# A change to a kernel

A Trainium2 kernel in Tile for eight cores. Each change is traced through the code before it is run; then its result is given, and at the end why.

## The inputs

From the reference program:

~~~python
D_MODEL = 2048
BATCH = 1
SEQ = 256
DEPTH = 1
MIX_W = D_MODEL // 2
DIFF_HEADS = 8
DIFF_HEAD_DIM = MIX_W // DIFF_HEADS // 2
DIFF_V_DIM = 2 * DIFF_HEAD_DIM
CONV_CH = MIX_W
CONV_WIDTH = 31
RET_HEADS = 8
RET_HEAD_DIM = MIX_W // RET_HEADS
N_BRANCH = 3
XATTN_HEADS = 4
XATTN_HEAD_DIM = D_MODEL // XATTN_HEADS
MEM_TOKENS = 256
FFN_HIDDEN = -(-8 * D_MODEL // (3 * 256)) * 256
ROPE_THETA = 10000.0
Q_BLOCK = 128
RET_CHUNK = 128
EPS = 1e-6
NEG_INF = -1e30
IN_SPLITS = [MIX_W, MIX_W, MIX_W,
             2 * CONV_CH,
             MIX_W, MIX_W, MIX_W, MIX_W,
             N_BRANCH * D_MODEL]
IN_COLS = sum(IN_SPLITS)
kernel_name = "hybrid_diffattn_conformer_retention_block"
_drawn_inputs = setup_float32
def setup_float32(seed: int = 0) -> dict:
    key = jax.random.key(0)
    ks = jax.random.split(key, 24)
    f32 = jnp.float32
    def nrm(k, shape, fan_in):
        return jax.random.normal(k, shape, f32) * fan_in ** -0.5
    def gain(k, shape):
        return 1.0 + 0.02 * jax.random.normal(k, shape, f32)
    return {
        "x": jax.random.normal(ks[0], (BATCH, SEQ, D_MODEL), f32),
        "mem": jax.random.normal(ks[1], (BATCH, MEM_TOKENS, D_MODEL), f32),
        "norm_mix": gain(ks[2], (DEPTH, D_MODEL)),
        "w_in": nrm(ks[3], (DEPTH, D_MODEL, IN_COLS), D_MODEL),
        "diff_lambda": 0.1 * jax.random.normal(ks[4], (DEPTH, 4, DIFF_HEAD_DIM), f32),
        "diff_subln": gain(ks[5], (DEPTH, DIFF_V_DIM)),
        "conv_w": nrm(ks[6], (DEPTH, CONV_WIDTH, CONV_CH), CONV_WIDTH),
        "conv_b": 0.02 * jax.random.normal(ks[7], (DEPTH, CONV_CH), f32),
        "conv_ln_g": gain(ks[8], (DEPTH, CONV_CH)),
        "conv_ln_b": 0.02 * jax.random.normal(ks[9], (DEPTH, CONV_CH), f32),
        "ret_gn_g": gain(ks[10], (DEPTH, MIX_W)),
        "w_branch": nrm(ks[11], (DEPTH, N_BRANCH, MIX_W, D_MODEL), MIX_W),
        "w_out": nrm(ks[12], (DEPTH, D_MODEL, D_MODEL), D_MODEL),
        "norm_xattn": gain(ks[13], (DEPTH, D_MODEL)),
        "norm_mem": gain(ks[14], (DEPTH, D_MODEL)),
        "xattn_wq": nrm(ks[15], (DEPTH, D_MODEL, D_MODEL), D_MODEL),
        "xattn_wkv": nrm(ks[16], (DEPTH, D_MODEL, 2 * D_MODEL), D_MODEL),
        "xattn_wo": nrm(ks[17], (DEPTH, D_MODEL, D_MODEL), D_MODEL),
        "norm_ffn": gain(ks[18], (DEPTH, D_MODEL)),
        "ffn_w13": nrm(ks[19], (DEPTH, D_MODEL, 2 * FFN_HIDDEN), D_MODEL),
        "ffn_w2": nrm(ks[20], (DEPTH, FFN_HIDDEN, D_MODEL), FFN_HIDDEN),
        "norm_final": gain(ks[21], (D_MODEL,)),
    }
def setup_float32(seed=0):
    import zlib
    import numpy as np
    out = dict(_drawn_inputs(seed))
    spreads = {}
    factors = {'norm_mix': 2.689,
     'diff_lambda': 8.0,
     'diff_subln': 5.912,
     'conv_b': 4.267,
     'conv_ln_g': 8.0,
     'conv_ln_b': 8.0,
     'ret_gn_g': 8.0,
     'norm_xattn': 8.0,
     'norm_mem': 8.0,
     'norm_ffn': 12.021,
     'norm_final': 7.615}
    for name, (base, spread) in spreads.items():
        noise = np.random.default_rng([zlib.crc32(name.encode()), seed]).standard_normal(out[name].shape)
        drawn = base * np.exp(spread * noise) if base else spread * noise
        out[name] = __import__('jax').numpy.asarray(drawn.astype(out[name].dtype))
    for name, factor in factors.items():
        out[name] = (out[name] * factor).astype(out[name].dtype)
    return out
def setup_inputs():
    return {k: jnp.asarray(v).astype(jnp.bfloat16) for k, v in setup_float32(0).items()}
~~~

## The kernel

This version passes the check below. Parts that the changes do not touch are left out, as marked.

~~~python
import math
import numpy as np
import ml_dtypes
import concourse.bass as bass
import concourse.tile as tile
from concourse import mybir
from concourse.replica_groups import get_cc_xor_peer_info
BF = mybir.dt.bfloat16
HF = mybir.dt.float16
F32 = mybir.dt.float32
ALU = mybir.AluOpType
ACTF = mybir.ActivationFunctionType
AX = mybir.AxisListType
GROUPS = [list(range(8))]
CORES = ("core_a", "core_b", "hbm")
EPS = 1e-6
HID = 704
def input_shard_spec():
    return {
        "x": (None, None, CORES),
        "mem": (None, None, CORES),
        "norm_mem": (None, CORES),
# ... lines 23 to 35 left out
def _tables():
    def bf(a):
        return np.asarray(a, np.float32).astype(ml_dtypes.bfloat16)
    ident = np.eye(128, dtype=np.float32)
    def rot(half, blocks):
        p = np.zeros((128, 128), np.float32)
        size = 2 * half
        for b in range(blocks):
            for i in range(half):
                p[b * size + i + half, b * size + i] = -1.0
                p[b * size + i, b * size + i + half] = 1.0
        return p
    mask = np.where(np.arange(128)[None, :] <= np.arange(128)[:, None], 0.0, -1e30)
    t = np.arange(256, dtype=np.float32)
    dinv = (10000.0 ** (-np.arange(0, 64, 2, dtype=np.float32) / 64)).astype(np.float32)
    rinv = (1.0 / (10000.0 ** np.linspace(0.0, 1.0, 64, dtype=np.float32))).astype(np.float32)
    dang = (t[:, None] * dinv[None, :]).astype(np.float32).T
    rang = (t[:, None] * rinv[None, :]).astype(np.float32).T
# ... lines 54 to 58 left out
    trig = np.concatenate([cosd, sind, cosr, sinr], 1).astype(np.float16)
    lg = np.log1p(-np.exp2(-5.0 - np.arange(8, dtype=np.float64)))
    i = np.arange(128)[None, :]
    j = np.arange(128)[:, None]
# ... lines 63 to 68 left out
def kernel(tc, ins, outs):
# ... lines 70 to 79 left out
    own_sp, pair_sp = pid % 2, pid // 2
    own_pe, peer_pe = pid_pe % 2, (pid_pe + 1) % 2
    own_dve = pid_dve % 2
    x = ins["x"]
    mem = ins["mem"]
    w_in = ins["w_in"]
    OFF = {'wca': 0, 'wcb': 4096, 'wrq': 8192, 'wrk': 12288, 'wtk': 16384, 'wdq': 28672, 'wdk': 32768, 'wg0': 36864, 'wg1': 45056, 'wg2': 53248, 'w13': 0, 'aa0': 45056, 'wkv': 61440, 'wo': 45056, 'gfin': 69632, 'aT0': 73728, 'aT1': 75264, 'wb': 77824, 'aa1': 77824, 'xr': 114944, 'rbs': 124160, 'ms': 139520, 'mn': 140544, 'mpay': 141568, 'sjunk': 142592, 'sjunk2': 143104, 'xpay': 123136, 'mr': 90112, 'x1a0': 98304, 'x1a1': 102528, 'diag': 98560, 'oa0': 106752, 'oa1': 110848, 'xT': 106752, 'o0': 106752, 'o1': 110848, 'wq': 114944, 'wout': 131328, 'w2': 114944, 'both0': 137472, 'cabS': 143616, 'cabR': 144640, 'rqkS': 145664, 'rqkR': 146688, 'dqkS': 147712, 'dqkR': 148736, 'tkS': 149760, 'tkR': 162304, 'both1': 138496, 'yall': 139520, 'x2a0': 139520, 'x2a1': 143744, 'mga0': 151808, 'mga1': 156032, 'cst': 151808, 'csta': 153856, 'fa0': 151808, 'fa1': 156032, 'tabs': 160256, 'packed': 164352, 'x10': 164352, 'x11': 165376, 'mgd0': 166400, 'rgs': 167168, 'yc': 168192, 'u': 169216, 'rq_o': 169792, 'rk_o': 170304, 'dq_o': 170816, 'dk_o': 171328, 'x20': 167168, 'x21': 168192, 'x2h0': 169216, 'x2h1': 169728, 'x2l0': 170240, 'x2l1': 170752, 'oT0': 171264, 'x1p0': 57344, 'x1p1': 57888, 'x2p0': 58432, 'x2p1': 58976, 'fp0': 59520, 'fp1': 60064, 'fact0': 90112, 'fth00': 98560, 'fth01': 99968, 'fact1': 94336, 'fth10': 101376, 'fth11': 102784, 'cmu': 155904, 'kh': 160256, 'vh': 162304, 'wsrc': 151808}
    from contextlib import ExitStack
    with ExitStack() as st:
        P_ = st.enter_context(tc.tile_pool(name="main", bufs=1))
        BIG = st.enter_context(tc.tile_pool(name="big", bufs=1))
        class P:
            @staticmethod
            def tile(shape, dtype, name):
                if name in OFF:
                    return BIG.tile(shape, dtype, name=name, offset=OFF[name])
                return P_.tile(shape, dtype, name=name)
        st.enter_context(tc.manual_schedule(engines={mybir.EngineType.PE, mybir.EngineType.Pool, mybir.EngineType.DVE, mybir.EngineType.Activation}))
        WK = st.enter_context(tc.tile_pool(name="wk", bufs=2))
        nhalf = P.tile([128, 4], F32, name="nhalf")
        nc.gpsimd.memset(nhalf[:], -0.5)
        def rsq(dst, src):
            nc.gpsimd.tensor_tensor(dst, src, nhalf[0:src.shape[0], 0:src.shape[1]], op=ALU.pow)
        PS = st.enter_context(tc.tile_pool(name="ps", bufs=1, space=bass.MemoryType.PSUM))
        def psA(shape, name, dtype=F32):
            return PS.tile(shape, dtype, name=name, tag="A", bufs=4)
        def psB(shape, name, dtype=F32):
            return PS.tile(shape, dtype, name=name, tag="B", bufs=2)
        def psC(shape, name, dtype=F32):
            return PS.tile(shape, dtype, name=name, tag="C", bufs=2)
        loads = []
        depth = [3]
        def load(dst, src, hold=None):
            d = nc.sync.dma_start(out=dst, in_=src)
            if hold is not None:
                tc.add_manual_dep(
# ... lines 116 to 119 left out
            if len(loads) >= depth[0]:
                tc.add_manual_dep(
# ... lines 122 to 124 left out
                )
            loads.append(d)
            return d
        ident = P.tile([128, 128], BF, name="ident")
        nc.scalar.dma_start(out=ident[:], in_=ident_d[:, :])
        xs = P.tile([128, 2, 256], BF, name="xs")
        nc.sync.dma_start(out=xs[:], in_=x[0, :, :].rearrange("(t p) c -> p t c", p=128))
        ms = P.tile([128, 2, 256], BF, name="ms")
        nc.sync.dma_start(out=ms[:], in_=mem[0, :, :].rearrange("(t p) c -> p t c", p=128))
        gv = P.tile([18, 128], BF, name="gv")
        nc.scalar.dma_start(out=gv[0:16, :], in_=ins["norm_mix"][0, :].rearrange("(k p) -> k p", p=128))
        nc.scalar.dma_start(out=gv[16:18, :], in_=ins["norm_mem"][0, :].rearrange("(k p) -> k p", p=128))
        def halfload(dst, col0, hold=None):
            load(dst, w_in[0, bass.ds(own_sp * 1024, 1024), bass.ds(pair_sp * 256 + col0, 256)].rearrange("(k p) c -> p k c", p=128), hold)
        wca = P.tile([128, 8, 256], BF, name="wca"); halfload(wca[:], 3072)
        wg = {}
        def gload(b):
            w_ = P.tile([128, 16, 256], BF, name=f"wg{b}")
            for hh in range(2):
                row = own_sp * 1024 if hh == 0 else (1 - own_sp) * 1024
                load(w_[:, hh * 8:hh * 8 + 8, :],
                     w_in[0, bass.ds(row, 1024), bass.ds(pid * 256 + 9216 + b * 2048, 256)].rearrange("(k p) c -> p k c", p=128))
            wg[b] = w_
        class Exchange:
            def __init__(self, outs, stream):
                self.ctx = tc.collective(replica_groups=GROUPS, shared_outs=outs, sems=len(outs), stream=stream)
                self.cc = self.ctx.__enter__()
            def gather(self, i, dst, src):
                inc = self.cc.remote_dma_broadcast_einops(dst, src, remote_sem=self.cc.sems[i], repeat="R p f -> S p R f")
                self.cc.wait_inc(self.cc.sems[i], inc, acquire=[dst])
            def swap(self, i, dst):
                for arm in tc.SwitchCoreId([mybir.EngineType.Pool], n=128):
                    par = arm.logical % 2
                    peer = get_cc_xor_peer_info(arm.logical, 1)
                    self.cc.remote_dma(dst[:, par], dst[:, par], remote_sem=self.cc.sems[i], pid=peer.peer_pid,
                                       routing_id=peer.peer_routing_id, dma_engine_mask=peer.peer_dma_mask)
                    self.cc.wait_inc(self.cc.sems[i], bin(peer.peer_dma_mask).count("1"), acquire=[dst[:, 1 - par]])
            def pair(self, i, dst, mine):
                for arm in tc.SwitchCoreId([mybir.EngineType.Pool], n=128):
                    peer = get_cc_xor_peer_info(arm.logical, 1)
                    self.cc.remote_dma(dst, mine, remote_sem=self.cc.sems[i], pid=peer.peer_pid,
                                       routing_id=peer.peer_routing_id, dma_engine_mask=peer.peer_dma_mask)
                    self.cc.wait_inc(self.cc.sems[i], bin(peer.peer_dma_mask).count("1"), acquire=[dst])
            def close(self):
                self.ctx.__exit__(None, None, None)
        ident16 = P.tile([128, 128], HF, name="ident16")
        identf = P.tile([128, 128], F32, name="identf")
        wsrc = P.tile([128, 256], HF, name="wsrc")
        nc.vector.memset(wsrc[:], 0.0)
        def warm(n, name, src=None):
            src = dec if src is None else src
            p = psC([128, 256], name)
            for i in range(n):
                nc.tensor.matmul(p[:], lhsT=src[:, 0:128], rhs=src[:], start=True, stop=True)
        sts = [P.tile([128, 2], F32, name=f"st{i}") for i in range(2)]
        sta = [P.tile([128, 8, 2], F32, name=f"sta{i}") for i in range(2)]
        xr = P.tile([128, 8, 2, 256], BF, name="xr")
        mr = P.tile([128, 8, 2, 256], HF, name="mr")
        x0 = Exchange([sta[0][:], xr[:], sta[1][:]], "g")
        nc.gpsimd.tensor_copy(identf[:], ident[:])
        warm(14, "warm0", wsrc)
        gcol = P.tile([128, 18], F32, name="gcol")
        def columns(src, name, dtype, idn):
            p = psA([128, 2, 256], f"{name}_tp", dtype)
            for t in range(2):
                for c in range(2):
                    nc.tensor.transpose(p[:, c, t * 128:(t + 1) * 128], src[:, t, c * 128:(c + 1) * 128], idn[:])
            return p
        def gained(p, g0, name, dtype):
            pay = P.tile([128, 2, 256], dtype, name=f"{name}pay")
            for c in range(2):
                d = nc.vector.tensor_scalar(pay[:, c, :], p[:, c, :], gcol[:, g0 + c:g0 + c + 1], None, op0=ALU.mult)
            return pay, d
        sjunk = P.tile([128, 256], BF, name="sjunk")
        sjunk2 = P.tile([128, 256], BF, name="sjunk2")
        def squares_act(src, i, t):
            nc.scalar.activation(sjunk[:], src[:, t, :], ACTF.Square, scale=2048 ** -0.5, accum_out=sts[i][:, t:t + 1])
        def rstd(i):
            r = P.tile([128, 2], F32, name=f"rstd{i}")
            nc.vector.tensor_reduce(r[:], sta[i][:].rearrange("p r f -> p f r"), axis=AX.X, op=ALU.add)
            nc.vector.tensor_scalar(r[:], r[:], EPS, None, op0=ALU.add)
            rsq(r[:], r[:])
            return r
        def spread(r, name):
            p = psB([128, 256], name)
            for t in range(2):
                nc.tensor.matmul(p[:, t * 128:(t + 1) * 128], lhsT=r[:, t:t + 1].broadcast_to([128, 128]), rhs=identf[:], start=True, stop=True)
            return p
        squares_act(xs, 0, 0)
        nc.vector.scalar_tensor_tensor(sjunk2[:], in0=xs[:, 1, :], scalar=1.0 / 2048, in1=xs[:, 1, :], op0=ALU.mult, op1=ALU.mult, accum_out=sts[0][:, 1:2])
        x0.gather(0, sta[0][:], sts[0][:])
        px_ = columns(xs, "x", BF, ident)
        xpay = P.tile([128, 2, 256], BF, name="xpay")
        xpay_done = nc.vector.tensor_copy(xpay[:], px_[:])
        x0.gather(1, xr[:].rearrange("p r a b -> p r (a b)"), xpay[:].rearrange("p a b -> p (a b)"))
        squares_act(ms, 1, 0)
        squares_act(ms, 1, 1)
        x0.gather(2, sta[1][:], sts[1][:])
        pt = psC([128, 18], "pt_g", BF)
        nc.tensor.transpose(pt[:], gv[:], ident[0:18, 0:18])
        nc.vector.tensor_copy(gcol[:, 0:8], pt[:, bass.ds(own_dve * 8, 8)])
        nc.vector.tensor_copy(gcol[:, 8:16], pt[:, bass.ds((1 - own_dve) * 8, 8)])
        nc.vector.tensor_copy(gcol[:, 16:18], pt[:, 16:18])
        xres = P.tile([128, 2, 256], F32, name="xres")
        nc.scalar.copy(xres[:], px_[:])
        warm(16, "warm1", wsrc)
        rx = rstd(0)
        rbx = spread(rx, "rbx")
        rbs = P.tile([128, 256], F32, name="rbs")
        nc.scalar.copy(rbs[:], rbx[:])
        xT = P.tile([128, 16, 256], HF, name="xT")
        def scale_x(hh, ks):
            for k in ks:
                row = own_dve * 8 if hh == 0 else (1 - own_dve) * 8
                nc.vector.scalar_tensor_tensor(xT[:, hh * 8 + k, :], in0=xr[:].rearrange("p r a b -> p (r a) b")[:, bass.ds(row + k, 1), :].rearrange("p o b -> p (o b)"),
                                               scalar=gcol[:, hh * 8 + k:hh * 8 + k + 1], in1=rbs[:], op0=ALU.mult, op1=ALU.mult)
        scale_x(0, range(8))
        nc.gpsimd.tensor_copy(ident16[:], ident[:])
        x0.close()
        wcb = P.tile([128, 8, 256], BF, name="wcb"); halfload(wcb[:], 4096, xpay_done)
        depth[0] = 2
        wrq = P.tile([128, 8, 256], BF, name="wrq"); halfload(wrq[:], 5120)
        sv = P.tile([32, 128], BF, name="sv")
        nc.sync.dma_start(out=sv[0:31, :], in_=ins["conv_w"][0, :, :])
        nc.sync.dma_start(out=sv[31:32, :], in_=ins["conv_b"][:, :])
        packed = P.tile([128, 384], BF, name="packed")
        nc.sync.dma_start(out=packed[:], in_=packed_d[:, :])
        rotd, rotr, mask = packed[:, 0:128], packed[:, 128:256], packed[:, 256:384]
        wrk = P.tile([128, 8, 256], BF, name="wrk"); halfload(wrk[:], 6144)
        wtk = P.tile([128, 8, 3, 256], BF, name="wtk")
        for i, col in enumerate((7168, 8192, 2048)):
            halfload(wtk[:, :, i, :], col)
        tabs = P.tile([128, 4, 256], HF, name="tabs")
        nc.sync.dma_start(out=tabs[:].rearrange("p a b -> p (a b)"), in_=trig_d[:, :])
        dec = P.tile([128, 256], HF, name="dec")
        nc.sync.dma_start(out=dec[:], in_=dec_d[bass.ds(pid * 128, 128), :])
        dl = P.tile([128, 4, 64], BF, name="dl")
        nc.sync.dma_start(
# ... lines 263 to 265 left out
        sw = P.tile([8, 128], BF, name="sw")
        for r0, src in enumerate(("conv_ln_g", "conv_ln_b", "ret_gn_g", "diff_subln")):
            nc.sync.dma_start(out=sw[r0:r0 + 1, :], in_=ins[src][:, :])
        nc.sync.dma_start(out=sw[4:6, :], in_=ins["norm_xattn"][0, :].rearrange("(k p) -> k p", p=128))
        nc.sync.dma_start(out=sw[6:8, :], in_=ins["norm_ffn"][0, :].rearrange("(k p) -> k p", p=128))
        depth[0] = 2
        wdq = P.tile([128, 8, 256], BF, name="wdq"); halfload(wdq[:], 0)
        wdk = P.tile([128, 8, 256], BF, name="wdk"); halfload(wdk[:], 1024)
        for b in (2, 0, 1):
            gload(b)
        def kparts(dst, src, pieces=2):
            ks = 16 // pieces
            return [(dst[:, hh * ks:(hh + 1) * ks, :],
                     src[hh * ks * 128:(hh + 1) * ks * 128, :].rearrange("(k p) c -> p k c", p=128)) for hh in range(pieces)]
        def kload(dst, src, pieces=2):
            for a in kparts(dst, src, pieces):
                load(*a)
        wb = P.tile([128, 3, 8, 256], BF, name="wb")
        for b in (2, 0, 1):
            load(wb[:, b], ins["w_branch"][0, b, :, :].rearrange("(k p) c -> p k c", p=128))
        wkv = P.tile([128, 16, 512], BF, name="wkv")
        def kvload(s_):
            for hh in range(2):
                load(wkv[:, hh * 8:hh * 8 + 8, s_ * 256:(s_ + 1) * 256],
                     ins["xattn_wkv"][0, hh * 1024:(hh + 1) * 1024, bass.ds(pid * 256 + s_ * 2048, 256)].rearrange("(k p) c -> p k c", p=128))
        depth[0] = 2
        kvload(0)
        wout = P.tile([128, 16, 256], BF, name="wout"); kload(wout[:], ins["w_out"][0, :, :])
        kvload(1)
        wq = P.tile([128, 16, 512], BF, name="wq"); kload(wq[:], ins["xattn_wq"][0, :, :], 4)
        def xk(k):
            return xT[:, k, :]
        def half_mm(w_, who, name):
            p = psA([128, 256], name)
            for k in range(8):
                nc.tensor.matmul(p[:], lhsT=w_[:, k, bass.ds(who * 128, 128)], rhs=xk(k), start=k == 0, stop=k == 7)
            return p
        def half_pair(ws, who, name):
            ps = [psA([128, 256], f"{name}{c}") for c in range(len(ws))]
            for k in range(8):
                for p, w_ in zip(ps, ws):
                    nc.tensor.matmul(p[:], lhsT=w_[:, k, bass.ds(who * 128, 128)], rhs=xk(k), start=k == 0, stop=k == 7)
            return ps
        def give(i, ws, name):
            S = P.tile([128, 2, 256], HF, name=f"{name}S")
            ps = half_pair(ws, peer_pe, f"p{name}g")
            for c, p in enumerate(ps):
                nc.scalar.copy(S[:, c, :], p[:])
            px.pair(i, recv[name][:].rearrange("p a b -> p (a b)"), S[:].rearrange("p a b -> p (a b)"))
        def keep(ws, name):
            return [half_mm(w_, own_pe, f"p{name}{c}k") for c, w_ in enumerate(ws)]
        def rope_raw(p, other, name):
            raw = WK.tile([128, 256], HF, name=f"{name}_raw", tag="b", bufs=5)
            nc.vector.tensor_tensor(raw[:], p[:], other, op=ALU.add)
            return raw
        def rope_rot(raw, rotm, ti, name, scale=1.0):
            pr_ = psC([128, 256], f"{name}_rot")
            nc.tensor.matmul(pr_[:], lhsT=rotm, rhs=raw[:], start=True, stop=True)
            t1 = WK.tile([128, 256], F32, name=f"{name}_t1", tag="f", bufs=8)
            nc.vector.scalar_tensor_tensor(t1[:], in0=raw[:], scalar=scale, in1=tabs[:, ti, :], op0=ALU.mult, op1=ALU.mult)
            return pr_, t1
        def rope_fin(pr_, t1, ti, name, scale=1.0):
            t2 = WK.tile([128, 256], F32, name=f"{name}_t2", tag="f", bufs=8)
            nc.vector.scalar_tensor_tensor(t2[:], in0=pr_[:], scalar=scale, in1=tabs[:, ti + 1, :], op0=ALU.mult, op1=ALU.mult)
            o = P.tile([128, 256], HF, name=f"{name}_o")
            nc.vector.tensor_tensor(o[:], t1[:], t2[:], op=ALU.add)
            return o
        recv = {n: P.tile([128, 2, w], HF, name=f"{n}R") for n, w in (("cab", 256), ("rqk", 256), ("tk", 384), ("dqk", 256))}
        cst = P.tile([128, 4], F32, name="cst")
        csta = P.tile([128, 8, 4], F32, name="csta")
        px = Exchange([recv["cab"][:], recv["rqk"][:], recv["tk"][:], recv["dqk"][:], csta[:], mr[:]], "p")
        ones = P.tile([128, 128], BF, name="ones")
        nc.gpsimd.memset(ones[:], 1.0)
        u = P.tile([128, 286], HF, name="u")
        nc.vector.memset(u[:, 0:30], 0.0)
        sel = P.tile([128, 64], F32, name="sel")
        nc.vector.tensor_copy(sel[:], identf[:, bass.ds((pid_dve % 2) * 64, 64)])
        scol = P.tile([128, 40], F32, name="scol")
        pt2 = psC([128, 32], "pt_s", BF)
        nc.tensor.transpose(pt2[:], sv[:], ident[0:32, 0:32])
        nc.vector.tensor_copy(scol[:, 0:32], pt2[:])
        def exchanged(i, ws, name, pool, split=False):
            S = P.tile([128, 2, 256], HF, name=f"{name}S")
            kept = []
            for c, w_ in enumerate(ws):
                pg, pk = psA([128, 256], f"p{name}{c}g"), pool([128, 256], f"p{name}{c}k")
                for ks in ([[k] for k in range(8)] if split and c == 0 else [range(8)]):
                    for p, who in ((pg, peer_pe), (pk, own_pe)):
                        for k in ks:
                            nc.tensor.matmul(p[:], lhsT=w_[:, k, bass.ds(who * 128, 128)], rhs=xk(k), start=k == 0, stop=k == 7)
                nc.scalar.copy(S[:, c, :], pg[:])
                kept.append(pk)
            px.pair(i, recv[name][:].rearrange("p a b -> p (a b)"), S[:].rearrange("p a b -> p (a b)"))
            return kept
        pca, pcb = exchanged(0, (wca, wcb), "cab", psC, True)
        diag = P.tile([128, 31, 128], BF, name="diag")
        def taps_diag(taps):
            for k in taps:
                nc.vector.tensor_scalar(diag[:, k, :], ident[:], scol[:, k:k + 1], 0.5, op0=ALU.mult, op1=ALU.mult)
        taps_diag(range(18))
        cb = WK.tile([128, 256], F32, name="cb", tag="f", bufs=8)
        nc.vector.tensor_tensor(cb[:], pcb[:], recv["cab"][:, 1, :], op=ALU.add)
        ca = WK.tile([128, 256], F32, name="ca", tag="f", bufs=8)
        nc.vector.tensor_tensor(ca[:], pca[:], recv["cab"][:, 0, :], op=ALU.add)
        cth = WK.tile([128, 256], F32, name="cth", tag="f", bufs=8)
# ... lines 371 to 375 left out
        tks = P.tile([128, 2, 384], HF, name="tks")
        rgs = P.tile([128, 2, 128], F32, name="rgs")
        def tk_mm(ps, i):
            for t in range(2):
                for who, p in zip((peer_pe, own_pe), (ps["g", t], ps["k", t])):
                    for k in range(8):
                        nc.tensor.matmul(p[:, i, :], lhsT=xk(k)[:, t * 128:(t + 1) * 128], rhs=wtk[:, k, i, bass.ds(who * 128, 128)], start=k == 0, stop=k == 7)
        def tk_fin(t, p):
            nc.vector.tensor_tensor(tks[:, t, :], p[:].rearrange("p a b -> p (a b)"), recv["tk"][:, t, :], op=ALU.add)
        def tk_gate(t):
            th = WK.tile([128, 128], F32, name=f"rgth{t}", tag="rgth")
            nc.scalar.activation(th[:], tks[:, t, 128:256], ACTF.Tanh, scale=0.5)
            nc.vector.scalar_tensor_tensor(rgs[:, t, :], in0=th[:], scalar=1.0, in1=tks[:, t, 128:256], op0=ALU.add, op1=ALU.mult)
        yrT = P.tile([128, 256], HF, name="yrT")
        def ret_scores(t):
            sc = []
            for kb in range(t + 1):
                p = psB([128, 128], f"prs{t}{kb}")
                nc.tensor.matmul(p[:], lhsT=rkT[:, kb * 128:(kb + 1) * 128], rhs=rqT[:, t * 128:(t + 1) * 128], start=True, stop=True)
                s_ = WK.tile([128, 128], HF, name=f"rsc{t}{kb}", tag=f"rsc{kb}")
                d0 = 0 if kb == t else 128
                nc.vector.tensor_tensor(s_[:], p[:], dec[:, d0:d0 + 128], op=ALU.mult)
                sc.append(s_)
            return sc
        def ret_out(t, sc):
            py = psB([128, 128], f"pry{t}")
            for kb in range(t + 1):
                nc.tensor.matmul(py[:], lhsT=sc[kb][:], rhs=tks[:, kb, 0:128], start=kb == 0, stop=kb == t)
            bs = WK.tile([128, 6], F32, name=f"rbs{t}", tag="rbs")
            nc.vector.bn_stats(bs[:], py[:])
            ba = WK.tile([128, 2], F32, name=f"rba{t}", tag="rba")
            nc.vector.bn_aggr(ba[:], bs[:])
            rs = WK.tile([128, 1], F32, name=f"rrs{t}", tag="rrs")
            nc.vector.tensor_scalar(rs[:], ba[:, 1:2], EPS, None, op0=ALU.add)
            rsq(rs[:], rs[:])
            return py, ba, rs
        def ret_norm(t, py, ba, rs):
            yn = WK.tile([128, 128], F32, name=f"ryn{t}", tag="ryn")
            nc.vector.tensor_scalar(yn[:], py[:], ba[:, 0:1], rs[:], op0=ALU.subtract, op1=ALU.mult)
            yb_ = WK.tile([128, 128], HF, name=f"ryb{t}", tag="ryb")
            nc.vector.scalar_tensor_tensor(yb_[:], in0=yn[:], scalar=0.5, in1=rgs[:, t, :], op0=ALU.mult, op1=ALU.mult)
            return yb_
        def ret_T(t, yb_):
            pT = psC([128, 128], f"pryT{t}", HF)
            nc.tensor.transpose(pT[:], yb_[:], ident16[:])
            nc.scalar.activation(yrT[:, t * 128:(t + 1) * 128], pT[:], ACTF.Copy, scale=scol[:, 34:35])
        gth = P.tile([128, 3, 2, 256], HF, name="gth")
        halves = [(b, c, hh) for b in (2, 0, 1) for c in range(2) for hh in range(2)]
        pgate = {}
        def fill(n):
            for _ in range(n):
                b, c, hh = halves.pop(0)
                if hh == 0:
                    pgate[b, c] = psA([128, 256], f"pg{b}{c}")
                p = pgate[b, c]
                for k in range(hh * 8, hh * 8 + 8):
                    nc.tensor.matmul(p[:], lhsT=wg[b][:, k, c * 128:(c + 1) * 128], rhs=xT[:, k, :], start=k == 0, stop=k == 15)
                if hh == 1:
                    nc.scalar.activation(gth[:, b, c, :], p[:], ACTF.Tanh, scale=0.5)
        yaT = P.tile([128, 256], HF, name="yaT")
        def diff_scores(t):
            kw = (t + 1) * 128
            ps = [psB([128, 256], f"pds{t}{m}") for m in range(2)]
            for m, p in enumerate(ps):
                sl = slice(m * 64, m * 64 + 64)
                if t == 1:
# ... lines 442 to 444 left out
            mx = WK.tile([128, 2], F32, name=f"dmx{t}", tag="dmx")
            for m, p in enumerate(ps):
                nc.vector.tensor_reduce(mx[:, m:m + 1], p[:, 0:kw], axis=AX.X, op=ALU.max, negate=True)
            e = WK.tile([128, 2, 256], HF, name=f"de{t}", tag="de")
            sm = WK.tile([128, 2], F32, name=f"dsm{t}", tag="dsm")
            for m, p in enumerate(ps):
                nc.scalar.activation(e[:, m, 0:kw], p[:, 0:kw], ACTF.Exp, bias=mx[:, m:m + 1], accum_out=sm[:, m:m + 1])
            return e, sm
        def diff_weights(t, e, sm):
            nc.vector.reciprocal(sm[:], sm[:])
            dg = WK.tile([128, 2, 128], HF, name=f"ddg{t}", tag="ddg")
            nc.vector.tensor_scalar(dg[:, 0, :], ident16[:], sm[:, 0:1], None, op0=ALU.mult)
            nc.vector.tensor_scalar(dg[:, 1, :], ident16[:], sm[:, 1:2], nlam[:], op0=ALU.mult, op1=ALU.mult)
            return e, dg
        def diff_T(t, edg):
            e, dg = edg
            kw = (t + 1) * 128
            pT = psC([128, 256], f"pdwT{t}")
            for kb in range(t + 1):
                for m in range(2):
                    nc.tensor.matmul(pT[:, kb * 128:(kb + 1) * 128], lhsT=e[:, m, kb * 128:(kb + 1) * 128], rhs=dg[:, m, :], start=m == 0, stop=m == 1)
            wT = WK.tile([128, 256], HF, name=f"dwT{t}", tag="b", bufs=5)
            nc.vector.tensor_copy(wT[:, 0:kw], pT[:, 0:kw])
            return wT
        def diff_out(t, wT):
            py = psA([128, 128], f"pdy{t}")
            for kb in range(t + 1):
                nc.tensor.matmul(py[:], lhsT=wT[:, kb * 128:(kb + 1) * 128], rhs=tks[:, kb, 256:384], start=kb == 0, stop=kb == t)
            jk = WK.tile([128, 128], F32, name=f"djk{t}", tag="djk")
            s2 = WK.tile([128, 1], F32, name=f"ds2{t}", tag="ds2")
            nc.scalar.activation(jk[:], py[:], ACTF.Square, accum_out=s2[:])
            nc.vector.tensor_scalar(s2[:], s2[:], 1.0 / 128, EPS, op0=ALU.mult, op1=ALU.add)
            rsq(s2[:], s2[:])
            return py, s2
        def diff_norm(t, py, s2):
            yn = WK.tile([128, 128], HF, name=f"dyn{t}", tag="dyn")
            nc.vector.tensor_scalar(yn[:], py[:], s2[:], None, op0=ALU.mult)
            return yn
        def diff_fin(t, yn):
            pT2 = psC([128, 128], f"pdyT{t}", HF)
            nc.tensor.transpose(pT2[:], yn[:], ident16[:])
            nc.scalar.activation(yaT[:, t * 128:(t + 1) * 128], pT2[:], ACTF.Copy, scale=sub8[:])
        def kv_k(c, mid=None):
            p = psA([128, 256], f"pk{c}")
            for k in range(16):
                if k == 8 and mid:
                    mid()
                nc.tensor.matmul(p[:], lhsT=wkv[:, k, c * 128:(c + 1) * 128], rhs=mr[:, k // 2, k % 2, :], start=k == 0, stop=k == 15)
            nc.vector.tensor_copy(PAIR[0][:, bass.ds(own_dve, 1), c, :].rearrange("p o f -> p (o f)"), p[:])
        def kv_v(t, mid=None):
            p = psA([128, 256], f"pv{t}")
            for k in range(16):
                if k == 8 and mid:
                    mid()
                nc.tensor.matmul(p[:], lhsT=mr[:, k // 2, k % 2, t * 128:(t + 1) * 128], rhs=wkv[:, k, 256:512], start=k == 0, stop=k == 15)
            return nc.vector.tensor_copy(PAIR[1][:, bass.ds(own_dve, 1), t, :].rearrange("p o f -> p (o f)"), p[:])
        mparts, pbr = {}, {}
        def branch(t, b):
            ts_ = slice(t * 128, (t + 1) * 128)
            p = psA([128, 2, 128], f"pbr{t}{b}")
            for c in range(2):
                for R in range(8):
                    nc.tensor.matmul(p[:, c, :], lhsT=wb[:, b, R, c * 128:(c + 1) * 128], rhs=yall[:, b, R, ts_], start=R == 0, stop=R == 7)
            pbr[t, b] = p
        def finish(t, b):
            ts_ = slice(t * 128, (t + 1) * 128)
            p = pbr[t, b]
            m = WK.tile([128, 2, 128], F32, name=f"mg{t}{b}", tag="f", bufs=8)
            nc.vector.scalar_tensor_tensor(m[:], in0=gth[:, b, :, ts_], scalar=1.0, in1=p[:], op0=ALU.add, op1=ALU.mult)
            mparts[t, b] = m
            if b == 0:
                nc.vector.tensor_tensor(m[:], m[:], mparts[t, 2][:], op=ALU.add)
        def merge(t):
            mg = P.tile([128, 2, 128], HF, name=f"mgd{t}")
            d = nc.vector.tensor_tensor(mg[:], mparts[t, 0][:], mparts[t, 1][:], op=ALU.add)
            xm.gather(t, mga[t][:], mg[:].rearrange("p a b -> p (a b)"))
            return d
        ptk = {(w, t): psA([128, 3, 128], f"ptk{t}{w}") for t in range(2) for w in "gk"}
        tk_mm(ptk, 0)
        rqraw = rope_raw(prq, recv["rqk"][:, 0, :], "rq")
        rkraw = rope_raw(prk, recv["rqk"][:, 1, :], "rk")
        tk_mm(ptk, 1)
        rqr = rope_rot(rqraw, rotr, 2, "rq")
        rkr = rope_rot(rkraw, rotr, 2, "rk")
        rqT = rope_fin(*rqr, 2, "rq")
        rkT = rope_fin(*rkr, 2, "rk")
        scale_x(1, range(4, 8))
        tk_mm(ptk, 2)
        tkS = P.tile([128, 2, 384], HF, name="tkS")
        for t in range(2):
            nc.scalar.copy(tkS[:, t, :], ptk["g", t][:].rearrange("p a b -> p (a b)"))
        px.pair(2, recv["tk"][:].rearrange("p a b -> p (a b)"), tkS[:].rearrange("p a b -> p (a b)"))
        pt3 = psC([128, 8], "pt_w", BF)
        nc.tensor.transpose(pt3[:], sw[:], ident[0:8, 0:8])
        nc.vector.tensor_copy(scol[:, 32:40], pt3[:])
        rsc0 = ret_scores(0)
        lnh = P.tile([128, 2], F32, name="lnh")
        nc.vector.tensor_scalar_mul(lnh[:], scol[:, 32:34], 0.5)
        sub8 = P.tile([128, 1], F32, name="sub8")
        nc.vector.tensor_scalar_mul(sub8[:], scol[:, 35:36], 0.8)
        lp = P.tile([128, 2, 64], F32, name="lp")
        nc.vector.tensor_tensor(lp[:], dl[:, 0::2, :], dl[:, 1::2, :], op=ALU.mult)
        ls = P.tile([128, 2], F32, name="ls")
        nc.vector.tensor_reduce(ls[:], lp[:], axis=AX.X, op=ALU.add)
        le = P.tile([128, 2], F32, name="le")
# ... lines 550 to 556 left out
        nlam = P.tile([128, 1], F32, name="nlam")
        nc.vector.scalar_tensor_tensor(nlam[:], in0=le[:, 1:2], scalar=-0.2, in1=le[:, 0:1], op0=ALU.add, op1=ALU.subtract)
        pdq = half_mm(wdq, own_pe, "pdqk0k")
        ro0 = ret_out(0, rsc0)
        ro1 = ret_out(1, rsc1)
        pdk = half_mm(wdk, own_pe, "pdqk1k")
        pconv = psA([128, 256], "pconv")
        def conv_mm(taps):
            for k in taps:
                nc.tensor.matmul(pconv[:], lhsT=diag[:, k, :], rhs=u[:, k:k + 256], start=k == 0, stop=k == 30)
# ... lines 567 to 580 left out
        rcm = P.tile([128, 2], F32, name="rcm")
        nc.vector.tensor_scalar_min(rcm[:], rx[:], 1.0)
        rc2 = P.tile([128, 2], F32, name="rc2")
        nc.vector.tensor_tensor(rc2[:], rcm[:], rcm[:], op=ALU.mult)
        rce = P.tile([128, 2], F32, name="rce")
        nc.vector.tensor_scalar_mul(rce[:], rc2[:], 512 * EPS)
        nc.vector.tensor_scalar_mul(rc2[:], rc2[:], 512.0 / 2048)
        yc = P.tile([128, 256], F32, name="yc")
        nc.vector.tensor_scalar(yc[:], pconv[:], scol[:, 31:32], None, op0=ALU.add)
        ycb = WK.tile([128, 2, 256], HF, name="ycb", bufs=1)
        nc.scalar.activation(ycb[:, 0, :], pconv[:], ACTF.Identity, bias=scol[:, 31:32])
        nc.scalar.activation(ycb[:, 1, :], pconv[:], ACTF.Square, bias=scol[:, 31:32])
        pb = psB([128, 256], "prxb")
        for t in range(2):
            nc.tensor.matmul(pb[:, t * 128:(t + 1) * 128], lhsT=rcm[:, t:t + 1].broadcast_to([128, 128]), rhs=identf[:], start=True, stop=True)
        grx = P.tile([128, 2, 256], F32, name="grx")
        for c in range(2):
            nc.vector.tensor_scalar(grx[:, c, :], pb[:], scol[:, 36 + c:37 + c], None, op0=ALU.mult)
        fill(1)
        rm = rstd(1)
        mn = P.tile([128, 2, 256], HF, name="mn")
        for t in range(2):
            nc.vector.tensor_scalar(mn[:, t, :], ms[:, t, :], rm[:, t:t + 1], None, op0=ALU.mult)
        mpay, _d = gained(columns(mn, "m", HF, ident16), 16, "m", HF)
        px.gather(5, mr[:].rearrange("p r a b -> p r (a b)"), mpay[:].rearrange("p a b -> p (a b)"))
        pst = psC([128, 4], "pst")
        for i in range(4):
            nc.tensor.matmul(pst[:, i:i + 1], lhsT=ycb[:, i // 2, (i % 2) * 128:(i % 2 + 1) * 128], rhs=ones[:, 0:1], start=True, stop=True)
        nc.vector.tensor_copy(cst[:], pst[:])
        px.gather(4, csta[:], cst[:])
        px.close()
        yall = P.tile([128, 3, 8, 256], HF, name="yall")
        xy = Exchange([yall[:, 0], yall[:, 1], yall[:, 2]], "y")
        xy.gather(2, yall[:, 2], yrT[:])
        fill(1)
        dw0 = diff_weights(0, *d0)
        wT0 = diff_T(0, dw0)
# ... lines 618 to 623 left out
        csm = WK.tile([128, 4], F32, name="csm")
        nc.vector.tensor_reduce(csm[:], csta[:].rearrange("p r f -> p f r"), axis=AX.X, op=ALU.add)
        nc.vector.tensor_scalar(csm[:], csm[:], 1.0 / 1024, None, op0=ALU.mult)
        cm2 = WK.tile([128, 2], F32, name="cm2")
# ... lines 628 to 635 left out
        yn1 = diff_norm(1, *do1)
        pcs = psB([128, 512], "pcs")
        for i in range(4):
            nc.tensor.matmul(pcs[:, i * 128:(i + 1) * 128], lhsT=csm[:, i:i + 1].broadcast_to([128, 128]), rhs=identf[:], start=True, stop=True)
        cmu = P.tile([128, 2, 256], F32, name="cmu")
        nc.scalar.copy(cmu[:].rearrange("p a b -> p (a b)"), pcs[:])
        diff_fin(1, yn1)
        ycn = WK.tile([128, 256], F32, name="ycn", tag="f", bufs=8)
        nc.vector.tensor_tensor(ycn[:], yc[:], cmu[:, 0, :], op=ALU.subtract)
        nc.vector.tensor_tensor(ycn[:], ycn[:], cmu[:, 1, :], op=ALU.mult)
        zh = WK.tile([128, 256], F32, name="zh", tag="f", bufs=8)
        nc.vector.tensor_scalar(zh[:], ycn[:], lnh[:, 0:1], lnh[:, 1:2], op0=ALU.mult, op1=ALU.add)
        zth = WK.tile([128, 256], F32, name="zth", tag="f", bufs=8)
        nc.scalar.activation(zth[:], zh[:], ACTF.Tanh)
        ybT = P.tile([128, 256], HF, name="ybT")
        nc.vector.scalar_tensor_tensor(ybT[:], in0=zth[:], scalar=1.0, in1=zh[:], op0=ALU.add, op1=ALU.mult)
        xy.gather(0, yall[:, 0], yaT[:])
        xy.gather(1, yall[:, 1], ybT[:])
        fill(3)
        branch(0, 2)
# ... lines 656 to 659 left out
        w13 = P.tile([128, 16, 2 * HID], BF, name="w13")
        w13_parts = []
        for q4 in range(16):
            hh, s_, k0 = q4 // 8, q4 // 4 % 2, q4 % 4 * 4
            w13_parts.append((w13[:, k0:k0 + 4, s_ * HID + hh * 352:s_ * HID + (hh + 1) * 352],
                              ins["ffn_w13"][0, k0 * 128:(k0 + 4) * 128, bass.ds(pid * HID + s_ * 5632 + hh * 352, 352)]
                              .rearrange("(k p) c -> p k c", p=128)))
        def feed(n, hold=None):
            for _ in range(min(n, len(w13_parts))):
                load(*w13_parts.pop(0), hold=hold)
        PW = 264
        par_pe = pid_pe % 2
        def pack_pre(pay, val, gcols, name, factor=None):
            sq = WK.tile([128, 2, 128], BF, name=f"{name}_sq", tag="b", bufs=5)
            nc.scalar.activation(sq[:], val, ACTF.Square)
            if factor is not None:
                nc.vector.tensor_tensor(pay[:, 0:256].rearrange("p (a b) -> p a b", a=2), val[:], factor, op=ALU.mult)
                return sq
            for c in range(2):
                nc.vector.tensor_scalar(pay[:, c * 128:(c + 1) * 128], val[:, c, :], gcols[:, c:c + 1], None, op0=ALU.mult)
            return sq
        def pack_post(pay, sq, name):
            p = psB([128, 1], f"{name}_ps")
            for c in range(2):
                nc.tensor.matmul(p[:], lhsT=sq[:, c, :], rhs=ones[:, 0:1], start=c == 0, stop=c == 1)
            return nc.vector.tensor_copy(pay[:, 256:258].bitcast(F32), p[:])
        def wout_mm(t, mga, mid=None):
            ts_ = slice(t * 128, (t + 1) * 128)
            p = psA([128, 2, 128], f"pwo{t}")
            for c in range(2):
                if c == 1 and mid:
                    mid()
                for k in range(16):
                    nc.tensor.matmul(p[:, c, :], lhsT=wout[:, k, c * 128:(c + 1) * 128], rhs=mga[:, k // 2, (k % 2) * 128:(k % 2 + 1) * 128], start=k == 0, stop=k == 15)
            x1 = P.tile([128, 2, 128], F32, name=f"x1{t}")
            nc.vector.scalar_tensor_tensor(x1[:], in0=p[:], scalar=0.5, in1=xres[:, :, ts_], op0=ALU.mult, op1=ALU.add)
            pay = P.tile([128, PW], HF, name=f"x1p{t}")
# ... lines 697 to 699 left out
        def x1_send(t, pay, sq):
            d = pack_post(pay, sq, f"x1{t}")
            xx.gather(t, x1a[t][:].bitcast(F32), pay[:].bitcast(F32))
            return d
        def q_mm(t, x1a, mid=None):
            pq = psA([128, 4, 64], f"pq{t}")
            for d in range(4):
                if d == 2 and mid:
                    mid()
                for k in range(16):
                    nc.tensor.matmul(pq[:, d, :], lhsT=wq[:, k, d * 128:(d + 1) * 128],
                                     rhs=x1a[:, k // 2, bass.ds(par_pe * 64 + (k % 2) * 128, 64)], start=k == 0, stop=k == 15)
            qT = WK.tile([128, 4, 64], HF, name=f"qT{t}", tag="b", bufs=5)
            nc.scalar.copy(qT[:], pq[:])
            ss = WK.tile([128, 1], F32, name=f"xss{t}", tag="xss")
            nc.vector.tensor_reduce(ss[:], x1a[:, :, 256:258].bitcast(F32).rearrange("p r o -> p (r o)"), axis=AX.X, op=ALU.add)
            nc.vector.tensor_scalar(ss[:], ss[:], rc2[:, t:t + 1], rce[:, t:t + 1], op0=ALU.mult, op1=ALU.add)
            psel = psB([64, 1], f"psel{t}")
            nc.tensor.matmul(psel[:], lhsT=sel[:], rhs=ss[:], start=True, stop=True)
            sc = WK.tile([64, 1], F32, name=f"xsc{t}", tag="xsc")
# ... lines 720 to 722 left out
        def scores_mm(t, qT):
            p = psB([64, 256], f"pxs{t}")
            for d in range(4):
                nc.tensor.matmul(p[:], lhsT=qT[:, d, :], rhs=PAIR[0][:, d // 2, d % 2, :], start=d == 0, stop=d == 3)
            return p
        def softmax(t, p, sc):
            mx = WK.tile([64, 1], F32, name=f"xmx{t}", tag="xmx")
            nc.vector.tensor_reduce(mx[:], p[:], axis=AX.X, op=ALU.max)
            nc.vector.scalar_tensor_tensor(mx[:], in0=mx[:], scalar=-1.0, in1=sc[:], op0=ALU.mult, op1=ALU.mult)
            e = WK.tile([64, 256], HF, name=f"xe{t}", tag="b", bufs=5)
            sm = WK.tile([64, 1], F32, name=f"xsm{t}", tag="xsm")
            nc.scalar.activation(e[:], p[:], ACTF.Exp, bias=mx[:], scale=sc[:], accum_out=sm[:])
            nc.vector.reciprocal(sm[:], sm[:])
            dg = WK.tile([64, 64], HF, name=f"xdg{t}", tag="xdg")
            nc.vector.tensor_scalar(dg[:], ident16[0:64, 0:64], sm[:], None, op0=ALU.mult)
            return e, dg
        def pT_(t, edg):
            e, dg = edg
            pT = psC([128, 2, 64], f"pxT{t}")
            for mt in range(2):
                nc.tensor.matmul(pT[:, mt, :], lhsT=e[:, mt * 128:(mt + 1) * 128], rhs=dg[:], start=True, stop=True)
            wT = WK.tile([128, 2, 64], HF, name=f"xwT{t}", tag="b", bufs=5)
            nc.vector.tensor_copy(wT[:], pT[:])
            return wT
        def pv(t, wT):
            po = psB([128, 4, 64], f"pxo{t}")
            for d in range(4):
                for mt in range(2):
                    nc.tensor.matmul(po[:, d, :], lhsT=PAIR[1][:, d // 2, mt, (d % 2) * 128:(d % 2 + 1) * 128], rhs=wT[:, mt, :], start=mt == 0, stop=mt == 1)
            oT = P.tile([128, 4, 64], HF, name=f"oT{t}")
            d = nc.scalar.copy(oT[:], po[:])
            xx.gather(3 + t, oa[t][:].rearrange("p r a b -> p r (a b)"), oT[:].rearrange("p a b -> p (a b)"))
            return d
        def wo_mm(t, oa, x1, mid=None):
            p = psA([128, 2, 128], f"pxwo{t}")
            for c in range(2):
                if c == 1 and mid:
                    mid()
                for k in range(16):
# ... lines 762 to 764 left out
            x2 = P.tile([128, 2, 128], F32, name=f"x2{t}")
            nc.vector.tensor_tensor(x2[:], p[:], x1[:], op=ALU.add)
            pay = P.tile([128, PW], BF, name=f"x2p{t}")
# ... lines 768 to 770 left out
        def x2_send(t, x2, pay, sq):
            d = pack_post(pay, sq, f"x2{t}")
            xx.gather(5 + t, x2a[t][:].bitcast(F32), pay[:].bitcast(F32))
            if t == 0:
                feed(16, d)
            hi = P.tile([128, 2, 128], BF, name=f"x2h{t}")
            nc.scalar.copy(hi[:], x2[:])
            lo = P.tile([128, 2, 128], BF, name=f"x2l{t}")
            nc.vector.tensor_tensor(lo[:], x2[:], hi[:], op=ALU.subtract)
            return x2a[t], hi, lo
        def ffn1(t, x2a, mids={}):
            ss = WK.tile([128, 1], F32, name=f"fss{t}", tag="fss")
            nc.vector.tensor_reduce(ss[:], x2a[:, :, 256:258].bitcast(F32).rearrange("p r o -> p (r o)"), axis=AX.X, op=ALU.add)
            r = WK.tile([128, 2], F32, name=f"fr{t}", tag="fr")
# ... lines 785 to 787 left out
            act = P.tile([128, 768], BF, name=f"fact{t}")
            nc.vector.memset(act[:, 640:768], 0.0)
            for hh in range(2):
                pp = []
                for s in range(2):
                    p = None
                    for k in range(16):
                        if (hh, s, k) in mids:
                            mids[hh, s, k]()
                        if p is None:
                            p = psA([128, 352], f"pf{t}{hh}{s}")
                        nc.tensor.matmul(p[:], lhsT=x2a[:, k // 2, (k % 2) * 128:(k % 2 + 1) * 128],
                                         rhs=w13[:, k, s * HID + hh * 352:s * HID + (hh + 1) * 352], start=k == 0, stop=k == 15)
                    pp.append(p)
                th = P.tile([128, 352], F32, name=f"fth{t}{hh}")
# ... lines 803 to 809 left out
        def act_send(t, act):
            aT = P.tile([128, 6, 128], BF, name=f"aT{t}")
            pT = psC([128, 6, 128], f"pfT{t}", BF)
            for j in range(6):
                nc.tensor.transpose(pT[:, j, :], act[:, j * 128:(j + 1) * 128], ident[:])
            nc.vector.tensor_copy(aT[:, 0:3, :], pT[:, 0:3, :])
            d = nc.scalar.copy(aT[:, 3:6, :], pT[:, 3:6, :])
            if t == 0:
                w2load(range(5, 8), d)
                load(gfin[:], ins["norm_final"][bass.ds(pid * 256, 256)].unsqueeze(0).broadcast_to([128, 256]))
            ax.gather(t, aa[t][:].rearrange("p r a b -> p r (a b)"), aT[:].rearrange("p a b -> p (a b)"))
        def ffn2(t, aa, hi, lo, mid=None):
# ... lines 822 to 825 left out
            both = P.tile([128, 4, 128], BF, name=f"both{t}")
# ... lines 827 to 834 left out
            pay = P.tile([128, PW], BF, name=f"fp{t}")
            nc.vector.memset(pay[:, 256:PW], 0.0)
            nc.vector.tensor_tensor(pay[:, 0:256], p[:], gfin[:], op=ALU.mult)
            jk = WK.tile([128, 256], F32, name=f"fjk{t}", tag="f", bufs=8)
            nc.scalar.activation(jk[:], p[:], ACTF.Square, accum_out=pay[:, 256:258].bitcast(F32))
            final[0].gather(t, fa[t][:].bitcast(F32), pay[:].bitcast(F32))
            ss = WK.tile([128, 1], F32, name=f"gss{t}", tag="gss")
# ... lines 842 to 844 left out
            o = P.tile([128, 8, 256], BF, name=f"o{t}")
# ... lines 846 to 853 left out
        mga = [P.tile([128, 8, 256], HF, name=f"mga{t}") for t in range(2)]
# ... lines 855 to 863 left out
        wo = P.tile([128, 16, 256], BF, name="wo")
# ... lines 865 to 869 left out
        PAIR = [P.tile([128, 2, 2, 256], HF, name=n) for n in ("kh", "vh")]
        x1a = [P.tile([128, 8, PW], HF, name=f"x1a{t}") for t in range(2)]
        oa = [P.tile([128, 8, 4, 64], HF, name=f"oa{t}") for t in range(2)]
        x2a = [P.tile([128, 8, PW], BF, name=f"x2a{t}") for t in range(2)]
# ... lines 874 to 877 left out
        def send1(t):
            d = x1_send(t, x1s[t][1], x1s[t][2])
            feed(4, d)
        def send2(t):
            r2[t] = x2_send(t, *x2s[t])
        kv_k(0)
        def first():
            x1s[0] = wout_mm(0, mga[0])
# ... lines 886 to 910 left out
        gfin = P.tile([128, 256], BF, name="gfin")
        w2 = P.tile([128, 44, 256], BF, name="w2")
        def w2load(rs, hold=None):
            for R in rs:
                load(w2[:, R * 5:R * 5 + 5, :], ins["ffn_w2"][0, R * HID:R * HID + 640, :].rearrange("(k p) c -> p k c", p=128), hold=hold)
# ... lines 916 to 919 left out
        aa = [P.tile([128, 8, 6, 128], BF, name=f"aa{t}") for t in range(2)]
        ax = Exchange([aa[0][:], aa[1][:]], "a")
        act1 = ffn1(1, x2a[1], {(0, 1, 0): lambda: act_send(0, act0)})
        fa = [P.tile([128, 8, PW], BF, name=f"fa{t}") for t in range(2)]
        final = []
        def send3():
            act_send(1, act1)
            ax.close()
            final.append(Exchange([fa[0][:], fa[1][:]], "x"))
# ... lines 929 to 932 left out
~~~

## The check

Each version is built for the chip and then run in the instruction-level simulator with its race detector on. The run must end, and the outputs must be finite and agree with the reference within bounds. A version can fail by a data race, a semaphore race, a deadlock, NaN or inf, wrong values, a read of memory that it has not written, or a refusal by the build. The simulator fills memory that was never written with NaN and refuses most reads of bytes that still belong to an earlier tile. Tile gives a tile its slot at its first write; tiles of one tag take their slots in the order in which the code first writes them, while other ready work may be reordered; a deadlock over slots is found when the kernel is built.

## Change 1, to the kernel above

~~~diff
--- before.py
+++ after.py
@@ -347,14 +347,26 @@
         def exchanged(i, ws, name, pool, split=False):
             S = P.tile([128, 2, 256], HF, name=f"{name}S")
             kept = []
+            def mm(p, w_, who, ks):
+                for k in ks:
+                    nc.tensor.matmul(p[:], lhsT=w_[:, k, bass.ds(who * 128, 128)], rhs=xk(k), start=k == 0, stop=k == 7)
             for c, w_ in enumerate(ws):
-                pg, pk = psA([128, 256], f"p{name}{c}g"), pool([128, 256], f"p{name}{c}k")
-                for ks in ([[k] for k in range(8)] if split and c == 0 else [range(8)]):
-                    for p, who in ((pg, peer_pe), (pk, own_pe)):
-                        for k in ks:
-                            nc.tensor.matmul(p[:], lhsT=w_[:, k, bass.ds(who * 128, 128)], rhs=xk(k), start=k == 0, stop=k == 7)
+                pg = psA([128, 256], f"p{name}{c}g")
+                if split:
+                    kept.append(pool([128, 256], f"p{name}{c}k"))
+                if split and c == 0:
+                    for k in range(8):
+                        mm(pg, w_, peer_pe, [k])
+                        mm(kept[c], w_, own_pe, [k])
+                else:
+                    mm(pg, w_, peer_pe, range(8))
+                    if split:
+                        mm(kept[c], w_, own_pe, range(8))
                 nc.scalar.copy(S[:, c, :], pg[:])
-                kept.append(pk)
+            if not split:
+                for c, w_ in enumerate(ws):
+                    kept.append(pool([128, 256], f"p{name}{c}k"))
+                    mm(kept[c], w_, own_pe, range(8))
             px.pair(i, recv[name][:].rearrange("p a b -> p (a b)"), S[:].rearrange("p a b -> p (a b)"))
             return kept
         pca, pcb = exchanged(0, (wca, wcb), "cab", psC, True)
@@ -523,17 +535,23 @@
         tk_mm(ptk, 0)
         rqraw = rope_raw(prq, recv["rqk"][:, 0, :], "rq")
         rkraw = rope_raw(prk, recv["rqk"][:, 1, :], "rk")
+        rm = rstd(1)
+        mn = P.tile([128, 2, 256], HF, name="mn")
+        for t in range(2):
+            nc.vector.tensor_scalar(mn[:, t, :], ms[:, t, :], rm[:, t:t + 1], None, op0=ALU.mult)
         tk_mm(ptk, 1)
         rqr = rope_rot(rqraw, rotr, 2, "rq")
         rkr = rope_rot(rkraw, rotr, 2, "rk")
         rqT = rope_fin(*rqr, 2, "rq")
         rkT = rope_fin(*rkr, 2, "rk")
+        mpay, _d = gained(columns(mn, "m", HF, ident16), 16, "m", HF)
         scale_x(1, range(4, 8))
         tk_mm(ptk, 2)
         tkS = P.tile([128, 2, 384], HF, name="tkS")
         for t in range(2):
             nc.scalar.copy(tkS[:, t, :], ptk["g", t][:].rearrange("p a b -> p (a b)"))
         px.pair(2, recv["tk"][:].rearrange("p a b -> p (a b)"), tkS[:].rearrange("p a b -> p (a b)"))
+        px.gather(5, mr[:].rearrange("p r a b -> p r (a b)"), mpay[:].rearrange("p a b -> p (a b)"))
         pt3 = psC([128, 8], "pt_w", BF)
         nc.tensor.transpose(pt3[:], sw[:], ident[0:8, 0:8])
         nc.vector.tensor_copy(scol[:, 32:40], pt3[:])
@@ -597,12 +615,6 @@
         for c in range(2):
             nc.vector.tensor_scalar(grx[:, c, :], pb[:], scol[:, 36 + c:37 + c], None, op0=ALU.mult)
         fill(1)
-        rm = rstd(1)
-        mn = P.tile([128, 2, 256], HF, name="mn")
-        for t in range(2):
-            nc.vector.tensor_scalar(mn[:, t, :], ms[:, t, :], rm[:, t:t + 1], None, op0=ALU.mult)
-        mpay, _d = gained(columns(mn, "m", HF, ident16), 16, "m", HF)
-        px.gather(5, mr[:].rearrange("p r a b -> p r (a b)"), mpay[:].rearrange("p a b -> p (a b)"))
         pst = psC([128, 4], "pst")
         for i in range(4):
             nc.tensor.matmul(pst[:, i:i + 1], lhsT=ycb[:, i // 2, (i % 2) * 128:(i % 2 + 1) * 128], rhs=ones[:, 0:1], start=True, stop=True)
~~~

### Trace

1. The diff, in order.
- Hunk 1, `exchanged`: a nested `mm`; with `split` the give tile `pg` and the kept tile are written as before; without `split` the kept tiles are made and written after both give passes. Tag A, the tag of `pool`, and `S` are touched.
- Hunk 2a: `rm = rstd(1)` and `mn` move up, between `rkraw` and `tk_mm(ptk, 1)`. DVE and Pool, buffers `rstd1`, `sta[1]`, `ms`, `mn`.
- Hunk 2b: `mpay, _d = gained(columns(mn, "m", HF, ident16), 16, "m", HF)` moves up, between the rope lines and `scale_x(1, range(4, 8))`. PE and DVE, one tag A tile `m_tp`, buffers `mpay`, `gcol`.
- Hunk 2c: `px.gather(5, ...)` moves up behind `px.pair(2, ...)`. Semaphore 5 of `px`, buffer `mr`.
- Hunk 3: the same lines leave their place after `fill(1)`.

2. Split path of `exchanged`. The only visible call with `split=True` is `exchanged(0, (wca, wcb), "cab", psC, True)`. For c = 0, k = 0: `mm(pg, w_, peer_pe, [0])`, then `mm(kept[0], w_, own_pe, [0])`, both with start. At k = 4 neither start nor stop is set; at k = 7 both stop. For c = 1: eight on `pg`, then eight on `kept[1]`. This is the old instruction order. `pg` and `kept[c]` are separate tiles of tags A and C, so their open groups are in different banks, and one `start` cannot clear the other's bits. Closed.

3. Non-split path. For the pair that ends as `prq, prk` the call is in lines left out, so its pool argument is not visible. Order now: give c = 0 k 0..7, copy, give c = 1 k 0..7, copy, then kept 0 and kept 1. Each group runs `start` at k = 0 and `stop` at k = 7. `kept` is filled before the return, in index order c = 0, 1. Every give tile is read by `nc.scalar.copy(S[:, c, :], pg[:])`, which waits for nothing later. If the pool were psA, the total would be two give and two kept tiles, four slots of four; with psB or psC, two of two. The send reads only `S`. No failure follows from the visible lines.

4. Moved `rm = rstd(1)`. It reads `sta[1]`, written by `x0.gather(2, sta[1][:], sts[1][:])`, whose wait acquires `sta[1][:]`; `x0.close()` is also earlier. Sources `sts[1][:, 0:1]` and `[:, 1:2]` come from the two `squares_act(ms, 1, t)`. `rsq` is a Pool pow over `nhalf[0:128, 0:2]`, SBUF only, legal on Pool. DVE then waits for Pool at the `mn` multiplies. Could that close a cycle with Pool? Pool ahead of that pow holds sends such as pair 1, whose arrival `rqraw` needs anyway. The pow itself depends only on the DVE add before it. Closed.

5. `mn` bytes: offset 140544, 2·256·2 = 1024 bytes, up to 141568; `mpay` from 141568 up to 142592. `ms` is 139520 to 140544, `sjunk` starts at 142592. `wout` is 131328 plus 16·256·2 = 8192, ending at 139520. `yall` at 139520 (12288 bytes) covers them, but it is first written after this whole block both before and after the change. `mr` is 90112 + 8192 = 98304; `wb` ends at 77824 + 12288 = 90112, `diag` starts at 98560. No earlier tile in the printed table sits on `mr`. Closed for space.

6. `columns(mn, "m", HF, ident16)` in its new place. The line is `p = psA([128, 2, 256], f"{name}_tp", dtype)`, tag A with `bufs=4`. The transposes write HF with an HF identity and input, and `ident16` is written by `nc.gpsimd.tensor_copy(ident16[:], ident[:])` much earlier. Legal operands. Question: is a tag A slot free at this point?

7. Tag A holders there. `ptk = {(w, t): psA([128, 3, 128], f"ptk{t}{w}") for t in range(2) for w in "gk"}` makes four tag A tiles: g0, k0, g1, k1. They take slots at their first write. `tk_mm(ptk, 0)` runs t = 0: `ps["g", 0]`, then `ps["k", 0]`; t = 1: `ps["g", 1]`, then `ps["k", 1]`. After i = 0 all four tiles have been written, so all four slots are taken. PSUM has eight banks: A 4, B 2, C 2, so there is no fifth A slot.

8. When do those slots come back? `p[:, i, :]` is written for i = 0, 1, 2; the last writes are in `tk_mm(ptk, 2)`. The g tiles are then read by `nc.scalar.copy(tkS[:, t, :], ptk["g", t][:]...)`, and the k tiles by `tk_fin`, which needs `recv["tk"]` and so comes after `px.pair(2, ...)`. A slot is released only after all accessors of its tile. So no A slot is free before `tk_mm(ptk, 2)` has run on PE.

9. Where do the new transposes stand on PE? The code order is `tk_mm(ptk, 1)`, rope rotations, the four `nc.tensor.transpose(p[:, c, ...], src[:, t, ...], idn[:])` into `m_tp`, then `tk_mm(ptk, 2)`. PE is named in `tc.manual_schedule(engines={mybir.EngineType.PE, ...})`, so its instructions keep the order in which the code issues them. The first transpose needs an A slot; the earliest release needs the i = 2 matmuls, which stand behind that transpose on PE. That is a cycle: `m_tp` waits for `ptk0g`, whose last writer waits for `m_tp`.

10. Could another tile give back a slot instead? Five tiles are wanted at once: g0, k0, g1, k1 and `m_tp`. Earlier A tiles must already have been released for the four `ptk` tiles to get in. Neither the tags nor the counts leave room. In the old place, after `fill(1)`, the k tiles had long been read, so slots could turn over. The cycle follows from printed lines alone.

11. Remaining places. `gcol[:, 16:18]` is written early from `pt`. `px.gather(5, ...)` now precedes gather 4 on Pool, but each uses its own semaphore, `sems[5]` against `sems[4]`, and the destination `mr` is acquired by its own wait. Nothing else writes `mr` in the printed code before `kv_k`. The removed block took no other wait with it: `pst` reads only `ycb` and `ones`.

12. Weighing. The regrouped `exchanged` and the moved `rstd`, `mn` and gather raise no visible fault. The fifth tag A tile, first written between the i = 1 and i = 2 passes over four live `ptk` tiles, can never get a slot with PE in code order. This needs no timing and is met while slots are allotted at build. The forecast is a deadlock over slots found by the build.

Verdict before the run: it deadlocks (chance of passing: 3 in 100).

### Result

The version deadlocked.

~~~text
concourse.bass_interp.DeadlockException: Deadlock detected!
Tile wq_272 (needed by I-273, InstDMACopy from kernel.py::113) is waiting for a slot of tag 'offset=114944 bytes=16384 bufs=1 align_bytes=32' of pool 'big' (bufs=1); live tiles on the bytes of that tag's free slots: rbs_207, xr_135.
Tile m_tp_1031 (needed by I-1032, InstMatmult from kernel.py::191) is waiting for a slot of tag 'A' of pool 'ps' (bufs=4); all of that tag's slots are held by ptk0g_936, ptk0k_937, ptk1g_938, ptk1k_939.
If the tiles on a line above must be live at the same time, raise bufs= for their tag or give some of them another tag.
If tiles on the same bytes must be live at the same time, give one of them other bytes, for example with offset= or a larger ring window.
Core 0, ins I-275, InstDMACopy from kernel.py::113 deadlocked waiting for instruction I-273, InstDMACopy from kernel.py::113 to complete in instruction I-275
Core 0, ins I-276, InstDMACopy from kernel.py::113 deadlocked waiting for instruction I-274, InstDMACopy from kernel.py::113 to complete in instruction I-276
Core 0, ins I-1033, InstMatmult from kernel.py::191 deadlocked waiting for instruction I-1032, InstMatmult from kernel.py::191 to start in instruction I-1033
Core 0, ins I-1034, InstMatmult from kernel.py::191 deadlocked waiting for instruction I-1032, InstMatmult from kernel.py::191 to start in instruction I-1034
Core 0, ins I-1037, InstTensorScalarPtr from kernel.py::196 deadlocked waiting for instruction I-1034, InstMatmult from kernel.py::191 to complete in instruction I-1037
Core 0, ins I-1037, InstTensorScalarPtr from kernel.py::196 deadlocked waiting for instruction I-1035, InstMatmult fr
~~~

## Trying a fix

Steps 7 to 9: `m_tp_1031`, first written by I-1032, needs a fifth tag A slot; ptk0g_936 to ptk1k_938's fellow ptk1k_939 hold four. wq_272, waiting on rbs_207 and xr_135, follows: `scale_x` stands behind `mpay`. The repair takes a tag B slot, unheld by `ptk`.

~~~diff
--- before.py
+++ after.py
@@ -185,6 +185,6 @@
         warm(14, "warm0", wsrc)
         gcol = P.tile([128, 18], F32, name="gcol")
-        def columns(src, name, dtype, idn):
-            p = psA([128, 2, 256], f"{name}_tp", dtype)
+        def columns(src, name, dtype, idn, pool=psA):
+            p = pool([128, 2, 256], f"{name}_tp", dtype)
             for t in range(2):
                 for c in range(2):
@@ -545,5 +545,5 @@
         rqT = rope_fin(*rqr, 2, "rq")
         rkT = rope_fin(*rkr, 2, "rk")
-        mpay, _d = gained(columns(mn, "m", HF, ident16), 16, "m", HF)
+        mpay, _d = gained(columns(mn, "m", HF, ident16, psB), 16, "m", HF)
         scale_x(1, range(4, 8))
         tk_mm(ptk, 2)
~~~

The tile takes 1024 bytes, one bank of tag B. Printed B tiles before it have readers that stand earlier; if `prq` and `prk` are B tiles, `rqraw` and `rkraw` free them before `mn`. The later `ret_scores` tiles wait only for the `mpay` multiplies. The eight-bank total stays. The remaining risk is a B holder in lines left out, or a fault in the earlier gather 5 that the deadlock hid; both look small. Chance of passing: 87 in 100.

The patched version passed the check.

The run confirms that tag B holds `m_tp` without a deadlock; the patched version was not run on a chip. It cures the fault and gives up no hunk. Tag C is another place, not run. Two wordings are false. "ptk1k_938's": 938 is `ptk1g`. "wait only for the `mpay` multiplies": the `ret_scores` matmuls need `rkT` and `rqT`, and the first `ret_scores` tile can take the other of the two tag B slots, without waiting for those multiplies. The forecast on `prq` and `prk` guessed at left-out lines, and no hunk was tested alone.

## Why change 1 failed

The rule, from the code and the message: a slot is released only after all of its tile's accessors, and PE under `tc.manual_schedule` keeps code order, so no tile may be first written on PE while every slot of its tag is held and each release still needs a PE instruction behind that first write. Before the change the same `columns` call stood after `fill(1)`; `ret_out`, called earlier there, already reads `tks`, so the `ptk` tiles could be gone by then.

On a chip. The build stops while the instructions are being ordered, so no program exists and nothing reaches a chip.

The trace in hindsight. Step 9 decided it, with the slot counts of steps 7 and 8. One wording in step 11 is false: "now precedes gather 4 on Pool". `px.gather(5, ...)` stood before `px.gather(4, ...)` in the old place too, so that order did not change. Step 3 rested on the left-out call that makes `prq, prk`, and said so. The trace left out the chain through DVE that keeps `wq` waiting for `xr` and `rbs`. The patched version shows that the regrouped `exchanged` and the moved `rstd`, `mn` and gather pass the check together; no second fault showed.

To carry over. When a block that takes a PSUM tile is moved to where tiles of the same tag are still in use, count the tiles live there. If they hold every slot, see whether some access that each still needs before its release must come after the new tile's first write, by an engine's code order or by a dependency.
